# A change to a kernel

A Trainium2 kernel in Tile for eight cores. Each change is traced through the code before it is run; then its result is given, and at the end why.

## The inputs

From the reference program:

~~~python
D_MODEL = 1024
BATCH = 1
SEQ = 512
DEPTH = 1
GRID_W = 64
CTX_LEN = 256
N_BRANCH = 4
MIX_WIDTH = D_MODEL // N_BRANCH
POOL_WINDOWS = (2, 4, 8, 16)
POOL_GROUPS = len(POOL_WINDOWS)
FNET_GROUPS = 4
HYENA_ORDER = 2
HYENA_BANDS = 16
HYENA_POS_DIM = 1 + 2 * HYENA_BANDS
HYENA_FILTER_HIDDEN = 64
HYENA_DECAY_TARGET = 1e-2
HYENA_FAST_DECAY = 0.3
HYENA_SLOW_DECAY = 1.5
HYENA_DECAY_SHIFT = 0.05
SHORT_CONV = 3
NA_HEAD_DIM = 64
NA_HEADS = MIX_WIDTH // NA_HEAD_DIM
NA_WIN_H = 8
NA_WIN_W = 16
FFN_HIDDEN = 2816
EPS = 1e-6
NEG_INF = -1e30
POOL_OFF = 0
FNET_OFF = POOL_OFF + MIX_WIDTH
HYENA_OFF = FNET_OFF + MIX_WIDTH
NA_OFF = HYENA_OFF + 3 * MIX_WIDTH
GATE_OFF = NA_OFF + 3 * MIX_WIDTH
IN_WIDTH = GATE_OFF + N_BRANCH * D_MODEL
kernel_name = 'hybrid_pool_fnet_hyena_natten_dit_block'
~~~

The reference program's inputs, by name, type and shape, before any split over the cores:

~~~text
x: bfloat16 [1, 512, 1024]
c: bfloat16 [1, 1024]
ctx: bfloat16 [1, 256, 1024]
c_ctx: bfloat16 [1024]
w_mod: bfloat16 [1, 1024, 6144]
b_mod: bfloat16 [1, 6144]
norm1_g: bfloat16 [1, 1024]
norm2_g: bfloat16 [1, 1024]
w_in: bfloat16 [1, 1024, 6144]
pool_w: bfloat16 [1, 4, 64, 64]
pool_scale: bfloat16 [1, 256]
hyena_conv_w: bfloat16 [1, 3, 768]
hyena_conv_b: bfloat16 [1, 768]
hyena_filt_w1: bfloat16 [1, 33, 64]
hyena_filt_b1: bfloat16 [1, 64]
hyena_filt_w2: bfloat16 [1, 64, 64]
hyena_filt_b2: bfloat16 [1, 64]
hyena_filt_w3: bfloat16 [1, 64, 1024]
hyena_filt_b3: bfloat16 [1, 1024]
hyena_freq: bfloat16 [1, 64]
hyena_skip: bfloat16 [1, 2, 256]
na_rpb: bfloat16 [1, 4, 15, 31]
w_branch: bfloat16 [1, 4, 256, 1024]
w_out: bfloat16 [1, 1024, 1024]
ffn_w_up: bfloat16 [1, 1024, 5632]
ffn_conv_w: bfloat16 [1, 3, 2816]
ffn_conv_b: bfloat16 [1, 2816]
ffn_w_down: bfloat16 [1, 2816, 1024]
final_norm_g: bfloat16 [1024]
~~~

## The kernel

This version passes the check below. Parts that the changes do not touch are left out, as marked.

~~~python
import math
import ml_dtypes
import numpy as np
import concourse.bass as bass
from concourse import mybir
from concourse.libnrt import CoreAddress, get_dma_mask_from_physical
from concourse.replica_groups import logical_to_physical_core_id
BF = mybir.dt.bfloat16
F32 = mybir.dt.float32
AF = mybir.ActivationFunctionType
OP = mybir.AluOpType
ALL = ("core_a", "core_b", "hbm")
QUAD = ("core_a", "core_b")
D, L, C, EPS = 1024, 512, 256, 1e-6
FH = 2816
def input_shard_spec():
    return {
        "pool_w": (None, QUAD, None, "hbm"),
        "pool_scale": (None, ALL),
        "hyena_skip": (None, None, ALL),
        "na_rpb": (None, QUAD, None, None),
        "w_branch": (None, None, None, ALL),
        "w_out": (None, None, ALL),
        "ffn_w_down": (None, ALL, None),
        "ffn_conv_w": (None, None, ALL),
        "ffn_conv_b": (None, ALL),
    }
def _bf(a):
    return np.ascontiguousarray(np.asarray(a, np.float64).astype(np.float32)).astype(ml_dtypes.bfloat16)
def _f32(a):
    return np.ascontiguousarray(np.asarray(a, np.float64).astype(np.float32))
def _rows(a):
    n = a.shape[0] // 128
    return a.reshape(n, 128, a.shape[1]).transpose(1, 0, 2).reshape(128, -1)
def _tables():
    t = np.arange(L, dtype=np.float64)
# ... lines 37 to 39 left out
    tabs = {
# ... lines 41 to 43 left out
        "fS": _bf(_rows(-np.sin(fn[:, 0:256]))),
        "ident": _bf(np.eye(128)),
    }
    odd = th * np.outer(t, t + 0.5)
    tabs["kCS"] = _bf(np.concatenate([_rows(np.cos(odd[:, 0:256])), _rows(-np.sin(odd[:, 0:256]))], 1))
    tabs["blk"] = _f32(np.kron(np.eye(32), np.ones((4, 4))))
    c = np.arange(64, dtype=np.float64)
    ang = 2 * np.pi * np.outer(c, c) / 64
# ... lines 52 to 56 left out
    for gi, w in enumerate(wins):
        P = np.zeros((L, L))
# ... lines 59 to 72 left out
    sign = np.tile((-1.0) ** np.arange(128)[None, :, None], (8, 1, 1))
# ... lines 74 to 76 left out
    feats = np.concatenate([tt[:, None], np.cos(an), -np.sin(an)], 1)
    tabs["featsT"] = _f32(np.concatenate([feats.T, np.ones((1, L))], 0))
    q = np.arange(64)
    c0 = np.clip(q - 8, 0, 48)
    ok = (q[None, :] >= c0[:, None]) & (q[None, :] < c0[:, None] + 16)
    tabs["mask"] = _f32(np.tile(np.where(ok, 0.0, -1e30)[::-1], (2, 1)))
    tabs["flip"] = _bf(np.kron(np.eye(2), np.eye(64)[::-1]))
    return tabs
def kernel(tc, ins, outs):
    nc = tc.nc
    ET = mybir.EngineType
    with (
        tc.sbuf_pool(name="sb", bufs=1) as sb,
        tc.psum_pool(name="pmm", bufs=6) as pmm,
        tc.psum_pool(name="psc", bufs=1) as psc,
        tc.tile_pool(name="dr", bufs=1, space=bass.MemoryType.DRAM) as dr,
        tc.manual_schedule(engines={ET.PE, ET.Activation, ET.DVE, ET.Pool, ET.SP}),
    ):
        _body(tc, ins, outs, sb, pmm, psc, dr)
def _body(tc, ins, outs, sb, pmm, psc, dr):
    nc = tc.nc
    V, S, G, T = nc.vector, nc.scalar, nc.gpsimd, nc.tensor
    X = mybir.AxisListType.X
    pid = nc.partition_id()
    grp = pid // 2
    half = pid % 2
    hinv = (pid + 1) % 2
    tabs = {k: nc.inline_tensor(v, name="tab_" + k) for k, v in _tables().items()}
    out = outs[0]
    def mm():
        return pmm.tile([128, 512], F32, name="mm")
    def tpt():
        return mm()[:].bitcast(BF)
    def tile(shape, dt, name, tag=None):
        return sb.tile(shape, dt, name=name, tag=tag or name)
    dma = nc.sync.dma_start
    recent = []
    def big(dst, src, after=None):
        i = nc.sync.dma_start(dst, src)
        for d in [after] * (after is not None) + recent[-5:-4]:
            tc.add_manual_dep(
                i.ins, d.ins.name,
                mybir.DependencyInfo(mybir.DependencyClass.Sync, mybir.DependencyReason.DATA),
                reason="bulk loads in flight",
            )
        recent.append(i)
        return i
    mA = tile([128, 4], F32, "mA")
    mAe = tile([128, 8, 4], F32, "mAe")
    mB = tile([128, 4], F32, "mB")
    mBe = tile([128, 8, 4], F32, "mBe")
    yP, yF, yH = (tile([32, 512], BF, "y" + n) for n in "PFH")
    yN = tile([64, 256], BF, "yN")
    yPe, yFe, yHe = (tile([128, 2, 512], BF, "ye" + n) for n in "PFH")
    yNe = tile([128, 4, 256], BF, "yeN")
    mg = [tile([128, 256], BF, f"mg{i}") for i in range(2)]
    mge = [tile([128, 8, 256], BF, f"mge{i}") for i in range(2)]
    x1b = [tile([128, 256], BF, f"x1b{i}") for i in range(2)]
    xs = [tile([128, 256], BF, f"xs{i}") for i in range(2)]
    x1r = [tile([128, 8, 32], BF, f"x1r{i}") for i in range(2)]
    x1e = [tile([128, 8, 256], BF, f"x1e{i}") for i in range(2)]
    sq1 = [tile([1, 256], F32, f"sq1{i}") for i in range(2)]
    sqe = [tile([8, 256], F32, f"sqe{i}") for i in range(2)]
    rse = [tile([128, 8, 128], BF, f"rse{i}") for i in range(4)]
    og = [tile([128, 256], BF, f"og{i}") for i in range(2)]
    xt = tile([128, 2, 4, 64], BF, "xt")
    xe = [tile([128, 8, 256], BF, f"xe{i}") for i in range(2)]
    ctt = tile([128, 2, 4, 32], BF, "ctt")
    cte = tile([128, 8, 256], BF, "cte")
    wb_in = ins["w_branch"][0]
    bufs = [*xe, mAe, cte, mBe, yPe, yFe, yHe, yNe, *mge, *x1e, *sqe, *x1r, *rse]
    with tc.collective(replica_groups=[list(range(8))], shared_outs=[a[:] for a in bufs], sems=len(bufs) + 2) as cc:
        sems = list(cc.sems)
        ones = tile([128, 128], BF, "ones")
        V.memset(ones[:], 1.0)
        wsrc = tile([128, 512], BF, "wsrc")
        V.memset(wsrc[:], 0.0)
        tiny = tile([1, 2], F32, "tiny")
        V.memset(tiny[:], 0.0)
        c2 = tile([128, 2, 8], BF, "c2")
        S.activation(tiny[:, 1:2], tiny[:, 0:1], AF.Silu)
        S.dma_start(c2[:, 0, :], ins["c"][0].rearrange("(p k) -> p k", k=8))
        S.dma_start(c2[:, 1, :], ins["c_ctx"][:].rearrange("(p k) -> p k", k=8))
        wmod = ins["w_mod"][0].rearrange("(p k) n -> p k n", k=8)
        wA = tile([128, 8, 256], BF, "wA", "t2")
        xin = tile([128, 1024], BF, "xin", "t1")
        dma(xin[0:64], ins["x"][0, bass.ds(pid * 64, 64), :])
        dma(xin[64:96], ins["ctx"][0, bass.ds(pid * 32, 32), :])
        dma(wA[:], wmod[:, :, bass.ds(pid * 256, 256)])
        win = ins["w_in"][0].rearrange("(k p) n -> p k n", p=128)
        W1 = tile([128, 8, 416], BF, "W1", "t7")
        for s in range(3):
            big(W1[:, :, 32 * s:32 * s + 32], win[:, :, bass.ds(pid * 32 + 512 + 256 * s, 32)])
        feats = tile([34, 512], F32, "feats")
        dma(feats[:], tabs["featsT"][:, :])
        w1b = tile([34, 64], BF, "w1b")
        w2b = tile([65, 64], BF, "w2b")
        fqb = tile([65, 64], BF, "fqb")
        ident = tile([128, 128], BF, "ident")
        pra = tile([72, 128], BF, "pra")
        prb = tile([4, 128], BF, "prb")
        rpb = tile([15, 127], BF, "rpb")
        V.memset(rpb[:], 0.0)
        V.memset(prb[:], 0.0)
        G.dma_start(pra[0:48, :], ins["b_mod"][0].rearrange("(k p) -> k p", p=128))
        G.dma_start(pra[48:56, :], ins["norm1_g"][0].rearrange("(k p) -> k p", p=128))
        G.dma_start(pra[56:64, :], ins["norm2_g"][0].rearrange("(k p) -> k p", p=128))
        G.dma_start(pra[64:72, :], ins["final_norm_g"][:].rearrange("(k p) -> k p", p=128))
        cwv = ins["hyena_conv_w"][0].rearrange("j (s c) -> j s c", s=3)[:, :, bass.ds(pid * 32, 32)]
        G.dma_start(prb[0:3, 0:96].rearrange("j (s c) -> j s c", s=3), cwv)
        G.dma_start(rpb[:, 48:79], ins["na_rpb"][0, 0])
        S.dma_start(ident[:], tabs["ident"][:, :])
        prc = tile([4, 352], BF, "prc")
        dg = tile([97, 3, 96], BF, "dg")
        V.memset(dg[96:97], 0.0)
        dma(dg[96:97, 1, :].rearrange("a (s c) -> a s c", s=3), ins["hyena_conv_b"][:, :].rearrange("k (s c) -> k s c", s=3)[:, :, bass.ds(pid * 32, 32)])
        Mx = tile([128, 96], BF, "Mx")
        V.memset(Mx[:], 0.0)
# ... lines 195 to 205 left out
        B2 = tile([128, 1024], BF, "B2")
        fe = tile([128, 1], F32, "fe")
        V.memset(fe[:], EPS)
        def bcast(dst, src, pat, acq):
            sem = sems.pop(0)
            n = cc.remote_dma_broadcast_einops(dst, src, remote_sem=sem, **pat)
            cc.wait_inc(sem, n, acquire=[acq])
        AG = dict(repeat="R p f -> S p R f")
        YP = dict(repeat="R p s f -> S (R p) s f")
        def warm(n, w=512):
            ps = mm()
            for _ in range(n):
                T.matmul(ps[:, 0:w], ones[:], wsrc[:, 0:w], start=True, stop=True)
        cact = tile([128, 8, 2], BF, "cact")
        S.activation(cact[:].rearrange("p k w -> p w k"), c2[:], AF.Silu)
# ... lines 221 to 223 left out
        ss = tile([128, 4], F32, "ss")
        S.activation(junk[0:96], xin[0:96, 0:512], AF.Square, accum_out=ss[0:96, 0:1])
        S.dma_start(fqb[:], ins["hyena_freq"][0].partition_broadcast(65))
        S.dma_start(w1b[0:33], ins["hyena_filt_w1"][0])
# ... lines 228 to 236 left out
        for h in range(2):
            V.tensor_scalar(xn[0:96, 512 * h:512 * h + 512], xin[0:96, 512 * h:512 * h + 512], ss[0:96, 3:4], None, OP.mult)
            for k in range(4):
                T.transpose(tps[h][:, 96 * k:96 * k + 96], xn[0:96, 512 * h + 128 * k:512 * h + 128 * k + 128], ident[0:96, 0:96])
        tv = [t[:, 0:384].rearrange("p (k t) -> p k t", k=4) for t in tps]
        w3b = tile([65, 4, 32], BF, "w3b")
# ... lines 243 to 247 left out
        after = V.tensor_copy(xt[:, 1], tv[1][:, :, 0:64])
        bcast(xe[0][:], xt[:, 0].rearrange("p k t -> p (k t)"), AG, xe[0][:])
        psA = mm()
        for j in range(2):
            for k in range(8):
                T.matmul(psA[:, 2 * j:2 * j + 2], wA[:, k, 128 * j:128 * j + 128], cact[:, k, :], start=k == 0, stop=k == 7)
        V.tensor_copy(mA[:], psA[:, 0:4])
        bcast(mAe[:], mA[:], AG, mAe[:])
        bcast(xe[1][:], xt[:, 1].rearrange("p k t -> p (k t)"), AG, xe[1][:])
        S.activation(tiny[:, 1:2], tiny[:, 0:1], AF.Sin)
        for s in range(2):
# ... lines 259 to 261 left out
        decay = tile([128, 129], F32, "decay")
        dma(decay[:], tabs["decay"][bass.ds(pid, 1)].rearrange("a p f -> (a p) f"))
        sgn = decay[:, 128:129]
        big(W1[:, :, 352:416], win[:, :, bass.ds(grp * 64 + 1792, 64)])
# ... lines 266 to 277 left out
        def load_gate(b):
            for q in range(2):
                big(Wg[:, 4 * q:4 * q + 4, b, :], win[:, 4 * q:4 * q + 4, bass.ds(pid * 128 + 2048 + 1024 * b, 128)])
        load_gate(0)
        I2P = 1.0 / (2 * math.pi)
        MAGIC = 1.5 * 2.0 ** 23
# ... lines 284 to 286 left out
        def sin_reduce(ps):
            S.activation(yn[:], ps, AF.Identity, bias=magic[:, 0:1])
            V.scalar_tensor_tensor(yn[:], yn[:], MAGIC, ps, OP.subtract, OP.subtract)
        tpp = tpt()
        T.transpose(tpp[:, 0:72], pra[:], ident[0:72, 0:72])
        T.transpose(tpp[:, 72:76], prb[:], ident[0:4, 0:4])
        pc = tile([128, 76], F32, "pc")
        V.tensor_copy(pc[:], tpp[:, 0:76])
        bm, n1, n2, fg = pc[:, 0:48], pc[:, 48:56], pc[:, 56:64], pc[:, 64:72]
        warm(10)
        mAf = mAe[:].rearrange("p r (j w) -> p (r j) w", w=2)
        aX = tile([128, 8, 2], F32, "aX")
        bX = tile([128, 8, 2], F32, "bX")
        b2 = lambda ap: ap.unsqueeze(2).to_broadcast([128, 8, 2])
        gb1 = tile([128, 8], F32, "gb1")
        V.scalar_tensor_tensor(gb1[:], bm[:, 8:16], 1.0, n1, OP.add, OP.mult)
# ... lines 303 to 306 left out
        V.tensor_copy(ctt[:, 1], tv[1][:, :, 64:96])
        bcast(cte[:], ctt[:].rearrange("p h k t -> p (h k t)"), AG, cte[:])
        G.memset(h1[64:65, :], 1.0)
        G.memset(h2[64:65, :], 1.0)
# ... lines 311 to 315 left out
        rows = dr.tile([15, 127], BF, name="rows", addr_space="Local")
        G.dma_start(rows[:], rpb[:])
        G.dma_start(w3b[0:64], ins["hyena_filt_w3"][0].rearrange("k (s c) -> k s c", s=4)[:, :, bass.ds(pid * 32, 32)])
        G.dma_start(w3b[64:65], ins["hyena_filt_b3"][:, :].rearrange("k (s c) -> k s c", s=4)[:, :, bass.ds(pid * 32, 32)])
        G.dma_start(Mx[0:64, 0:32], ins["pool_w"][0, 0])
        G.dma_start(Mx[64:128, 32:96], tabs["fmix"][bass.ds(half, 1)].rearrange("a c n -> (a c) n"))
# ... lines 322 to 324 left out
        G.dma_start(skb[:], ins["hyena_skip"][0:1])
        bias = tile([128, 15, 64], BF, "bias")
        rv = rows[:]
        for h in range(2):
            dma(bias[64 * h:64 * h + 64], bass.AP(rv.tensor, rv.offset, [[1, 64], [127, 15], [1, 64]]))
        for h, lo in ((0, 0), (1, 64)):
            G.tensor_tensor(
                B2[64 * h:64 * h + 64, lo:lo + 960].rearrange("p (d c) -> p d c", d=15),
                bias[64 * h:64 * h + 64],
                mask[64 * h:64 * h + 64].unsqueeze(1).to_broadcast([64, 15, 64]),
                OP.add,
            )
# ... lines 337 to 347 left out
        xoc = tile([128, 4, 128], BF, "xoc")
        big(xoc[:], ins["x"][0].rearrange("(i p) n -> p i n", p=128)[:, :, bass.ds(pid * 128, 128)])
        load_gate(2)
        load_gate(3)
        wB = tile([128, 8, 512], BF, "wB")
        for q in range(4):
            big(wB[:, 2 * q:2 * q + 2, :], wmod[:, 2 * q:2 * q + 2, bass.ds(pid * 512 + 2048, 512)])
        wbr = tile([128, 3, 2, 128], BF, "wbr")
        big(wbr[:], wb_in[0:3].rearrange("b (p s) d -> p b (s d)", s=2))
        wup = ins["ffn_w_up"][0].rearrange("(k p) n -> p k n", p=128)
        Wup = tile([128, 8, 704], BF, "Wup", "t10")
        for q in range(2):
            for s in (1, 0):
                big(Wup[:, 4 * q:4 * q + 4, 352 * s:352 * s + 352], wup[:, 4 * q:4 * q + 4, bass.ds(pid * 352 + FH * s, 352)])
        MT = ((0, 128), (128, 128), (256, 96))
        hT = tile([128, 8, 512], BF, "hT", "t6")
        hcT = tile([128, 8, 256], BF, "hcT", "t5")
        def shift_scale(dst, src, k, w, eng):
            dv = dst[:, k, :].rearrange("p (r t) -> p r t", r=8)
            if eng is S:
                S.activation(dv, src, AF.Identity, bias=bX[:, k, w:w + 1], scale=aX[:, k, w:w + 1])
            else:
                V.tensor_scalar(dv, src, aX[:, k, w:w + 1], bX[:, k, w:w + 1], OP.mult, OP.add)
        for k in range(8):
            shift_scale(hT, xe[k // 4][:, :, 64 * (k % 4):64 * (k % 4) + 64], k, 0, S if k in (1, 5) else V)
        V.scalar_tensor_tensor(w1f[:], w1b[:], I2P, fqb[0:34], OP.mult, OP.mult)
        for j in range(3):
            V.tensor_scalar(dg[0:96, j, :], ident[0:96, 0:96], pc[0:96, 72 + j:73 + j], None, OP.mult)
        def proj(ps, lo, n):
            for k in range(8):
                T.matmul(ps, W1[:, k, lo:lo + n], hT[:, k, :], start=k == 0, stop=k == 7)
        gt = tile([128, 4, 512], BF, "gt", "t2")
        def gate(b, hf):
            ps = mm()
            hs = slice(256 * hf, 256 * hf + 256)
            for j in range(2):
                for k in range(8):
                    T.matmul(ps[:, 256 * j:256 * j + 256], Wg[:, k, b + j, :], hT[:, k, hs], start=k == 0, stop=k == 7)
                if j == 0:
                    yield
            S.activation(gt[:, b:b + 2, hs], ps[:].rearrange("p (j t) -> p j t", j=2), AF.Tanh, scale=0.5)
            yield
        psH = mm()
        proj(psH[0:96, :], 0, 96)
        psc0 = psc.tile([128, 2, 512], F32, name="sc")
        T.matmul(psc0[0:64, 0, :], w1f[:], feats[:], start=True, stop=True)
        S.copy(uH[0:96, 1:513], psH[0:96, :])
        S.activation(yn[:], psc0[0:64, 0, :], AF.Identity, bias=magic[:, 0:1])
        V.scalar_tensor_tensor(yn[:], yn[:], MAGIC, psc0[0:64, 0, :], OP.subtract, OP.subtract)
        V.scalar_tensor_tensor(w2f[:], w2b[:], I2P, fqb[:], OP.mult, OP.mult)
        S.activation(h1[0:64, :], yn[:], AF.Sin, scale=-2 * math.pi)
        psQ = mm()
        proj(psQ[:], 224, 128)
        qT = tile([64, 256], BF, "qT")
        kT = tile([64, 512], BF, "kT")
        psC = mm()
        for i in range(4):
            for j in range(3):
                T.matmul(psC[:, 96 * i:96 * i + 96], uH[:, 128 * i + j:128 * i + j + 128], dg[:, j, :], start=j == 0, stop=j == 2)
        T.matmul(psc0[0:64, 1, :], w2f[:], h1[:], start=True, stop=True)
        S.mul(qT[:], psQ[0:64, bass.ds(half * 256, 256)], 0.125)
        uz = tile([128, 4, 2, 32], BF, "uz")
# ... lines 410 to 415 left out
        sin_reduce(psc0[0:64, 1, :])
        S.activation(h2[0:64, :], yn[:], AF.Sin, scale=-2 * math.pi)
        psF0 = mm()
        proj(psF0[:], 96, 128)
        uPF = tile([128, 512], BF, "uPF")
        S.copy(uPF[:], psF0[:])
        psV = mm()
        for i in range(4):
            for k in range(8):
# ... lines 425 to 427 left out
        def ctx_cols(ks, eng):
            for k in ks:
                shift_scale(hcT, cte[:, :, 32 * k:32 * k + 32], k, 1, eng)
        ctx_cols(range(5), V)
        ps3 = mm()
        for i in range(4):
            T.matmul(ps3[:, 128 * i:128 * i + 128], h2[:, 128 * i:128 * i + 128], w3b[:].rearrange("k s c -> k (s c)"), start=True, stop=True)
        hr = tile([128, 4, 4, 32], BF, "hr")
        V.tensor_tensor(hr[:], ps3[:].rearrange("p (i s c) -> p i s c", i=4, s=4), decay[:, 0:128].rearrange("p (i c) -> p i c", i=4).unsqueeze(2).to_broadcast([128, 4, 4, 32]), OP.mult)
        hr5 = hr[:].rearrange("p i (o d) c -> p i o d c", o=2)
        hpm = tile([128, 4, 2, 2, 64], BF, "hpm")
        for n, op in enumerate((OP.add, OP.subtract)):
            V.tensor_tensor(hpm[:, :, n, 0].rearrange("p i (o c) -> p i o c", o=2), hr5[:, :, :, 0, :], hr5[:, :, :, 1, :], op)
        hf0 = hr5[0:1, 0, :, 0, :].unsqueeze(1).to_broadcast([1, 2, 2, 32])
        V.tensor_copy(hpm[0:1, 0, :, 0].rearrange("p s (o c) -> p s o c", o=2), hf0)
        V.tensor_scalar(hpm[:, :, :, 1], hpm[:, :, :, 0], sgn, None, OP.mult)
        psM = mm()
        for i in range(4):
            T.matmul(psM[:, 96 * i:96 * i + 96], uPF[:, 128 * i:128 * i + 128], Mx[:], start=True, stop=True)
        vm = tile([128, 4, 6, 32], BF, "vm")
        S.copy(vm[:, :, 0::2], psM[:, 0:384].rearrange("p (i s c) -> p i s c", i=4, s=3))
        ha = tile([128, 512], BF, "ha")
        S.activation(ha[:], hr[:].rearrange("p i s c -> p (i s c)"), AF.Abs)
        ctx_cols(range(5, 8), S)
        S.activation(vm[:, :, 3::2], vm[:, :, 2::2], AF.Copy, scale=sgn)
        def conv_fwd(z):
            psZ = mm()
            for s, tab in enumerate((hA, hB)):
                for ft in range(2):
                    lo = s * 128 + ft * 64
                    for i in range(4):
                        T.matmul(psZ[:, lo:lo + 64], tab[:, i, 128 * ft:128 * ft + 128], z[:, i, :], start=i == 0, stop=i == 3)
            return psZ
        def conv_mul(psZ, o):
            p1 = tile([128, 2, 128], F32, f"p1{o}", "p1")
            p2 = tile([128, 2, 128], F32, f"p2{o}", "p2")
            zv = psZ[:, 0:256].rearrange("p (s f c) -> p s f c", s=2, f=4)
            for a, p in ((0, p1), (1, p2)):
                V.tensor_tensor(p[:].rearrange("p s (f c) -> p s f c", f=4), zv, Kt[:, a, :, 32 * o:32 * o + 32].unsqueeze(1).to_broadcast([128, 2, 4, 32]), OP.mult)
            Y = tile([128, 2, 128], BF, f"Y{o}")
            V.tensor_tensor(Y[:, 0], p1[:, 0], p2[:, 1], OP.add)
            V.tensor_tensor(Y[:, 1], p1[:, 1], p2[:, 0], OP.subtract)
            return Y
        def conv_inv(Y, gate, dst):
            psI = mm()
            for i in range(4):
                for s, tab in enumerate((hA, hB)):
                    for ft in range(2):
                        T.matmul(psI[:, 64 * i:64 * i + 64], tab[:, ft, 128 * i:128 * i + 128], Y[:, s, 64 * ft:64 * ft + 64], start=s == 0 and ft == 0, stop=s == 1 and ft == 1)
            V.tensor_tensor(zt[:], psI[:, 0:256].rearrange("p (i h c) -> p i h c", i=4, h=2), gate, OP.mult)
            V.tensor_tensor(dst, zt[:, :, 0], zt[:, :, 1], OP.add)
# ... lines 479 to 508 left out
        xg = tile([128, 4, 2, 2, 32], F32, "xg")
        V.tensor_tensor(xg[:, :, :, 0], ux[:].rearrange("p i (o c) -> p i o c", o=2), rn[:].unsqueeze(1).to_broadcast([128, 4, 2, 32]), OP.mult)
        V.tensor_scalar(xg[:, :, :, 1], xg[:, :, :, 0], sgn, None, OP.mult)
        Kt = tile([128, 2, 4, 64], F32, "Kt")
        S.mul(Kt[:].rearrange("p s f c -> p (s f c)"), psK[:], 1.0 / 512)
        Y = conv_mul(psZ, 0)
        psX = mm()
        for k in range(8):
            T.matmul(psX[0:64, 0:256], W1[:, k, 288:352], hcT[:, k, :], start=k == 0, stop=k == 7)
# ... lines 518 to 524 left out
        S.copy(psf[:], psv[:])
        S.activation(yP[:], psP[0:32, :], AF.Identity, scale=psf[:, 0:1])
        bcast(yPe[:], yP[:].rearrange_multi_partition("(p s) f -> p s f", s=2), YP, yPe[:])
        S.activation(tiny[:, 1:2], tiny[:, 0:1], AF.Exp)
        z1 = tile([128, 4, 2, 32], BF, "z1")
        z2 = tile([128, 4, 32], BF, "z2")
        PT = tile([128, 6, 256], BF, "PT")
        def scores(t):
            sc = psc.tile([128, 2, 512], F32, name="sc")
            T.matmul(sc[:, 0, :], qT[:, 128 * t:128 * t + 128], kT[:], start=True, stop=False)
            T.matmul(sc[:, 0, :], flip[:], B2[:, bass.ds(hinv * 256 + (3 - 2 * t) * 64, 512)], start=False, stop=True)
            T.matmul(sc[:, 1, 0:256], qT[:, 128 * t:128 * t + 128], kcT[:], start=True, stop=True)
            scf = sc[:].rearrange("p b n -> p (b n)")[:, 0:768]
            nmx = tile([128, 1], F32, f"nmx{t}")
            V.tensor_reduce(nmx[:], scf, X, OP.max, negate=True)
            Pb = tile([128, 768], BF, f"Pb{t}")
            sm = tile([128, 1], F32, f"sm{t}")
            S.activation(Pb[:], scf, AF.Exp, bias=nmx[:, 0:1], accum_out=sm[:])
            return Pb, sm
        def soft(t, Pb, sm):
            V.reciprocal(sm[:], sm[:])
            V.tensor_scalar(Pb[:], Pb[:], sm[:, 0:1], None, OP.mult)
        def turn(t, Pb, eng):
            tp = tpt()
            for i in range(6):
                T.transpose(tp[:, 128 * i:128 * i + 128], Pb[:, 128 * i:128 * i + 128], ident[:])
            (S.copy if eng is S else V.tensor_copy)(PT[:, :, 128 * t:128 * t + 128], tp[:, 0:768].rearrange("p (i q) -> p i q", i=6))
        Pb0, sm0 = scores(0)
        g = gate(0, 0)
# ... lines 554 to 559 left out
        Y = conv_mul(psZ, 1)
        Pb1, sm1 = scores(1)
        psF = mm()
        for j in range(2):
            for n, (tab, lo) in enumerate(((fC, 2), (fS, 4))):
                for i in range(4):
                    T.matmul(psF[:, 64 * j:64 * j + 64], tab[:, i, 128 * j:128 * j + 128], vm[:, i, lo:lo + 2].rearrange("p h c -> p (h c)"), start=n == 0 and i == 0, stop=n == 1 and i == 3)
        yf = tile([128, 4, 32], BF, "yf")
        S.copy(yf[:].rearrange("p (h j) c -> p h j c", h=2), psF[:, 0:128].rearrange("p (j h c) -> p h j c", j=2, h=2))
# ... lines 569 to 576 left out
        for i in range(4):
            T.transpose(tpf[0:32, 128 * i:128 * i + 128], yf[:, i, :], ident[:])
        S.copy(yF[:], tpf[0:32, 0:512])
        bcast(yFe[:], yF[:].rearrange_multi_partition("(p s) f -> p s f", s=2), YP, yFe[:])
        tph = tpt()
        for i in range(4):
            T.transpose(tph[0:32, 128 * i:128 * i + 128], z2[:, i, :], ident[:])
        S.copy(yH[:], tph[0:32, 0:512])
        bcast(yHe[:], yH[:].rearrange_multi_partition("(p s) f -> p s f", s=2), YP, yHe[:])
        psO = mm()
        for i in range(6):
            T.matmul(psO[0:64, 0:256], vn[:, i, :], PT[:, i, :], start=i == 0, stop=i == 5)
        after = V.tensor_copy(yN[:], psO[0:64, 0:256])
        bcast(yNe[:], yN[:].rearrange_multi_partition("(p s) f -> p s f", s=4), YP, yNe[:])
        wout = tile([128, 8, 128], BF, "wout")
        for q in range(2):
            big(wout[:, 4 * q:4 * q + 4, :], ins["w_out"][0].rearrange("(k p) n -> p k n", p=128)[:, 4 * q:4 * q + 4, :], after)
        Wdn = tile([128, 3, 1024], BF, "Wdn", "t1")
        for m, (lo, n) in enumerate(MT):
            big(Wdn[0:n, m, :], ins["ffn_w_down"][0, lo:lo + n, :])
        blk = tile([128, 128], F32, "blk")
        dma(blk[:], tabs["blk"][:, :])
        tpx = tpt()
        for i in range(4):
            T.transpose(tpx[:, 128 * i:128 * i + 128], xoc[:, i, :], ident[:])
        for m, (lo, n) in enumerate(MT):
            T.transpose(tpx[0:n, 512 + 4 * m:516 + 4 * m], prc[:, lo:lo + n], ident[0:4, 0:4])
        xoT = tile([128, 512], F32, "xoT")
        S.copy(xoT[:], tpx[:, 0:512])
        cw = tile([128, 3, 4], F32, "cw")
        V.memset(cw[:], 0.0)
        for m, (lo, n) in enumerate(MT):
            V.tensor_copy(cw[0:n, m, :], tpx[0:n, 512 + 4 * m:516 + 4 * m])
        psB = mm()
        for j in range(4):
            for k in range(8):
                T.matmul(psB[:, j:j + 1], wB[:, k, 128 * j:128 * j + 128], cact[:, k, 0:1], start=k == 0, stop=k == 7)
        V.tensor_copy(mB[:], psB[:, 0:4])
        bcast(mBe[:], mB[:], AG, mBe[:])
        mbt = [tile([128, 4, 256], BF, f"mbt{hf}", ("t9", "t11")[hf]) for hf in range(2)]
        msum = [tile([128, 256], BF, f"msum{hf}") for hf in range(2)]
        def branch(hf, bs):
            hs = slice(256 * hf, 256 * hf + 256)
            pss = mm()
            for b in bs:
                ps = pss[:, 256 * (b - bs[0]):256 * (b - bs[0]) + 256]
                if b < 3:
                    ye = (yPe, yFe, yHe)[b]
                    for s in range(2):
                        T.matmul(ps, wbr[:, b, s, :], ye[:, s, hs], start=s == 0, stop=s == 1)
                else:
                    for s in range(4):
                        T.matmul(ps, wna[:, hf, s, :], yNe[:, s, :], start=s == 0, stop=s == 3)
            n = len(bs)
            m = mbt[hf]
            V.scalar_tensor_tensor(m[:, bs[0]:bs[0] + n, :], gt[:, bs[0]:bs[0] + n, hs], 1.0, pss[:, 0:256 * n].rearrange("p (b t) -> p b t", b=n), OP.add, OP.mult)
            if n == 2:
                V.tensor_tensor(msum[hf][:], m[:, 0, :], m[:, 1, :], OP.add)
            elif bs[0] == 2:
                V.tensor_tensor(msum[hf][:], msum[hf][:], m[:, 2, :], OP.add)
            else:
                V.tensor_tensor(mg[hf][:], msum[hf][:], m[:, 3, :], OP.add)
        def share_merged(hf):
            bcast(mge[hf][:], mg[hf][:], AG, mge[hf][:])
        modB = tile([128, 32], F32, "modB")
        sh2 = tile([128, 8], BF, "sh2")
# ... lines 643 to 648 left out
        UT = [(352 + lo, n) for lo, n in MT] + [(lo, n) for lo, n in MT]
        def mod_b():
            V.tensor_tensor(modB[:], mBe[:].rearrange("p r j -> p (r j)"), bm[:, 16:48], OP.add)
            V.tensor_copy(sh2[:], modB[:, 8:16])
            V.scalar_tensor_tensor(a2[:], modB[:, 16:24], 1.0, n2, OP.add, OP.mult)
            V.tensor_scalar(a2[:], a2[:], 32.0, None, OP.mult)
            V.tensor_scalar(g1h[:], modB[:, 0:8], 0.5, None, OP.mult)
            V.tensor_copy(g1o[:], g1h[:, bass.ds(pid, 1)])
            V.tensor_copy(a2o[:], a2[:, bass.ds(pid, 1)])
            V.tensor_tensor(ga2[:], g1o[:], a2o[:], OP.mult)
            V.tensor_scalar(xoa[:], xoT[:], a2o[:, 0:1], None, OP.mult)
        def residual(hf):
            ps = mm()
            hs = slice(256 * hf, 256 * hf + 256)
            for k in range(8):
                T.matmul(ps[:, 0:256], wout[:, k, :], mge[hf][:, k, :], start=k == 0, stop=k == 7)
            V.scalar_tensor_tensor(xs[hf][:], ps[:, 0:256], ga2[:, 0:1], xoa[:, hs], OP.mult, OP.add)
            bcast(x1e[hf][:], xs[hf][:], AG, x1e[hf][:])
            V.scalar_tensor_tensor(x1b[hf][:], ps[:, 0:256], g1o[:, 0:1], xoT[:, hs], OP.mult, OP.add)
            sqx = tile([128, 256], BF, f"sqx{hf}")
            V.tensor_tensor(sqx[:], x1b[hf][:], x1b[hf][:], OP.mult)
            return ps, sqx
        def squares(hf, ps, sqx):
            T.matmul(ps[0:1, 256:512], ones[:, 0:1], sqx[:], start=True, stop=True)
            V.tensor_copy(sq1[hf][:], ps[0:1, 256:512])
            bcast(sqe[hf][:], sq1[hf][:], dict(repeat="R p f -> S (R p) f"), sqe[hf][:])
        def own_x1(hf):
            src = x1b[hf][:].rearrange("p (s t) -> p s t", s=8)
            bcast(x1r[hf][:], src, dict(rearrange="R p S f -> S p R f"), x1r[hf][:])
        psb = []
        def shift_up(ms):
            if not psb:
                psb.append(mm())
            for m in ms:
                lo, n = UT[m]
                for k in range(8):
                    T.matmul(psb[0][0:n, m:m + 1], Wup[:, k, lo:lo + n], sh2[:, k:k + 1], start=k == 0, stop=k == 7)
# ... lines 686 to 708 left out
        for lo, n in ((0, 128), (2, 96), (3, 128), (5, 96)):
            w = 2 if n == 128 else 1
            V.tensor_copy(fb[0:n, lo:lo + w], psb[0][0:n, lo:lo + w])
        cb = tile([128, 3], F32, "cb")
# ... lines 713 to 725 left out
        def rstd(hf):
            hs = slice(256 * hf, 256 * hf + 256)
            ps = mm()
            for t in range(2):
                T.matmul(ps[:, t:t + 1], sqe[hf][:, 128 * t:128 * t + 128], onesF[0:8, 0:1], start=True, stop=True)
            V.tensor_scalar(rc[:, hf], ps[:, 0:2], D * EPS, None, OP.add)
            G.tensor_tensor(rc[:, hf], rc[:, hf], mhalf[:].to_broadcast([128, 2]), OP.pow)
            return ps
        def rspread(hf, ps):
            hs = slice(256 * hf, 256 * hf + 256)
            V.tensor_tensor(rd[:], ident[:].unsqueeze(1).to_broadcast([128, 2, 128]), rc[:, hf].unsqueeze(2).to_broadcast([128, 2, 128]), OP.mult)
            for t in range(2):
                T.matmul(ps[:, 256 + 128 * t:384 + 128 * t], onesF[:], rd[:, t], start=True, stop=True)
            S.copy(r2[:, hs], ps[:, 256:512])
        def up(hf, m):
            lo, n = UT[m]
            ps = mm()
            for k in range(8):
                T.matmul(ps[0:n, 0:256], Wup[:, k, lo:lo + n], x1e[hf][:, k, :], start=k == 0, stop=k == 7)
            return ps
        def span(hf):
            return ((0, 254), (254, 512))[hf]
        def g_norm(hf, m, ps):
            n = UT[m][1]
            hs = slice(256 * hf, 256 * hf + 256)
            a, b = span(hf)
            V.tensor_tensor(gp[0:n, m, 1 + hs.start:1 + hs.stop], ps[0:n, 0:256], r2[0:n, hs], OP.mult)
            S.activation(cu[0:n, m, a:b], gp[0:n, m, a:b], AF.Copy, scale=cw[0:n, m, 0:1])
            S.activation(ct[0:n, m, a:b], gp[0:n, m, a + 2:b + 2], AF.Copy, scale=cw[0:n, m, 2:3])
        def g_conv(hf, m):
            n = UT[m][1]
            a, b = span(hf)
            c1 = cu[0:n, m, a:b]
            V.scalar_tensor_tensor(c1, gp[0:n, m, a + 1:b + 1], cw[0:n, m, 1:2], c1, OP.mult, OP.add)
            V.tensor_tensor(c1, c1, ct[0:n, m, a:b], OP.add)
        def silu(hf, m):
            n = UT[m][1]
            a, b = span(hf)
            S.activation(sg[0:n, m, a:b], cu[0:n, m, a:b], AF.Silu, bias=cb[0:n, m:m + 1])
        def after_u(hf, m, ps):
            n = UT[m][1]
            hs = slice(256 * hf, 256 * hf + 256)
            V.tensor_tensor(cu[0:n, m, hs], ps[0:n, 0:256], r2[0:n, hs], OP.mult)
        def glu(m, a, b):
            n = UT[m][1]
            V.scalar_tensor_tensor(act[0:n, m, a:b], cu[0:n, 3 + m, a:b], fb[0:n, 3 + m:4 + m], sg[0:n, m, a:b], OP.add, OP.mult)
# ... lines 772 to 775 left out
        g0 += [up(0, 2)]
        own_x1(0)
        own_x1(1)
        g_norm(0, 0, g0[0])
        g_norm(0, 1, g0[1])
        squares(1, p1, sqx1)
        g_conv(0, 0)
        silu(0, 0)
        g_norm(0, 2, g0[2])
        g_conv(0, 1)
        silu(0, 1)
        u0 = [up(0, 3), up(0, 4)]
        pr = rstd(1)
        after_u(0, 3, u0[0])
        g_conv(0, 2)
        silu(0, 2)
        u0 += [up(0, 5)]
        rspread(1, pr)
        after_u(0, 4, u0[1])
        after_u(0, 5, u0[2])
        g1 = [up(1, 0)]
        glu(0, 0, 254)
        g1 += [up(1, 1), up(1, 2)]
        g_norm(1, 0, g1[0])
        glu(1, 0, 254)
        g_norm(1, 1, g1[1])
        g_conv(1, 0)
        silu(1, 0)
        glu(2, 0, 254)
        g_norm(1, 2, g1[2])
        g_conv(1, 1)
        silu(1, 1)
        glu(0, 254, 256)
        g_conv(1, 2)
        silu(1, 2)
        S.activation(tiny[:, 1:2], tiny[:, 0:1], AF.Sqrt)
        u1 = [up(1, 3), up(1, 4), up(1, 5)]
        after_u(1, 3, u1[0])
        glu(1, 254, 256)
        glu(2, 254, 256)
        glu(0, 256, 512)
        rsb = tile([128, 2, 8, 8, 32], BF, "rsb", "t6")
        def down(hf):
            hs = slice(256 * hf, 256 * hf + 256)
            for q in range(4):
                split = hf and q == 3
                pss = [mm(), mm()] if split else [mm()] * 2
                for j in range(2):
                    dt = 2 * q + j
                    for m, (lo, n) in enumerate(MT):
                        T.matmul(pss[j][:, 256 * j:256 * j + 256], Wdn[0:n, m, 128 * dt:128 * dt + 128], act[0:n, m, hs], start=m == 0, stop=m == 2)
                for j in range(2):
                    dt = 2 * q + j
                    src = pss[j][:, 256 * j:256 * j + 256].rearrange("p (s t) -> p s t", s=8)
                    if (q % 2 or not hf) and not (split and j == 0):
                        S.activation(rsb[:, hf, :, dt, :], src, AF.Copy, scale=modB[:, 24 + dt:25 + dt])
                    else:
                        V.tensor_scalar(rsb[:, hf, :, dt, :], src, modB[:, 24 + dt:25 + dt], None, OP.mult)
                if q % 2:
                    p = q // 2
                    src = rsb[:, hf, :, 4 * p:4 * p + 4, :].rearrange("p s j t -> p s (j t)")
                    bcast(rse[2 * hf + p][:], src, dict(rearrange="R p S f -> S p R f"), rse[2 * hf + p][:])
        down(0)
        after_u(1, 4, u1[1])
        glu(1, 256, 512)
        after_u(1, 5, u1[2])
        glu(2, 256, 512)
        down(1)
        xf = [tile([128, 2, 128], BF, f"xf{i}") for i in range(2)]
        sq2 = [tile([128, 2, 128], BF, f"sq2{i}") for i in range(2)]
        r3 = [tile([128, 2], F32, f"r3{i}") for i in range(2)]
        po, pq, pss = [mm(), mm()], [mm(), mm()], [mm(), mm()]
        fgb = fg.rearrange("p (q j) -> p j q", j=2).unsqueeze(2).to_broadcast([128, 2, 32, 4])
        def perm(a):
            return a[:].rearrange("p j (t q) -> p j t q", q=4)
        def total(hf, p):
            ps = pss[hf][:, 128 * p:128 * p + 128]
            T.matmul(ps, ident[:], x1r[hf][:, 4 * p:4 * p + 4, :].rearrange("p r t -> p (r t)"), start=True, stop=False)
            for r in range(8):
                T.matmul(ps, ident[:], rse[2 * hf + p][:, r, :], start=False, stop=r == 7)
        def pv(hf):
            return pss[hf][:, 0:256].rearrange("p (q j t) -> p j t q", q=4, j=2)
        def sq_sum(hf):
            S.activation(perm(sq2[hf]), pv(hf), AF.Square)
            for j in range(2):
                T.matmul(pq[hf][:, 0:1], sq2[hf][:, j], ones[:, 0:1], start=j == 0, stop=j == 1)
            V.tensor_copy(r3[hf][:, 0:1], pq[hf][:, 0:1])
            V.tensor_tensor(perm(xf[hf]), pv(hf), fgb, OP.mult)
        def finish(hf):
            T.matmul(pq[hf][:, 1:2], blk[:], r3[hf][:, 0:1], start=True, stop=True)
            for j in range(2):
                T.matmul(po[hf][:, 128 * j:128 * j + 128], xf[hf][:, j], ident[:], start=True, stop=True)
            S.activation(r3[hf][:, 1:2], pq[hf][:, 1:2], AF.Sqrt, scale=1.0 / D, bias=fe[:, 0:1])
            V.reciprocal(r3[hf][:, 1:2], r3[hf][:, 1:2])
            V.tensor_scalar(og[hf][:], po[hf][:, 0:256], r3[hf][:, 1:2], None, OP.mult)
        total(0, 0)
        total(0, 1)
        sq_sum(0)
        total(1, 0)
        finish(0)
        total(1, 1)
        sq_sum(1)
        finish(1)
        oge = mge
        osem = [sems.pop(), sems.pop()]
        for arm in tc.SwitchCoreId([mybir.EngineType.Pool], n=128):
            r = arm.logical % 8
            root = logical_to_physical_core_id(arm.logical - r, 0)
            def engines(k):
                return get_dma_mask_from_physical(logical_to_physical_core_id(arm.logical - r + k, 0), root)
            for hf in range(2):
                if r:
                    to = CoreAddress.from_physical(root)
                    cc.remote_dma(oge[hf][:, r], og[hf][:], remote_sem=osem[hf], pid=to.pnc, routing_id=to.rid, dma_engine_mask=engines(r))
                else:
                    cc.wait_inc(osem[hf], sum(engines(k).bit_count() for k in range(1, 8)), acquire=[oge[hf][:]])
    for hf in range(2):
        rows = out[0, 256 * hf:256 * hf + 256].rearrange("(r t) (q f) -> (t q) r f", r=8, q=4)
        S.dma_start(rows[:, 0], og[hf][:])
        dma(rows[:, 1:8], oge[hf][:, 1:8])
~~~

## The check

Each version is built for the chip and then run in the instruction-level simulator with its race detector on. The run must end, and the outputs must be finite and agree with the reference within bounds. A version can fail by a data race, a semaphore race, a deadlock, NaN or inf, wrong values, a read of memory that it has not written, or a refusal by the build. The simulator fills memory that was never written with NaN and refuses most reads of bytes that still belong to an earlier tile. Tile gives a tile its slot at its first write; tiles of one tag take their slots in the order in which the code first writes them, while other ready work may be reordered; a deadlock over slots is found when the kernel is built.

## Change 1, to the kernel above

~~~diff
--- before.py
+++ after.py
@@ -137,14 +137,14 @@
     x1e = [tile([128, 8, 256], BF, f"x1e{i}") for i in range(2)]
     sq1 = [tile([1, 256], F32, f"sq1{i}") for i in range(2)]
     sqe = [tile([8, 256], F32, f"sqe{i}") for i in range(2)]
-    rse = [tile([128, 8, 128], BF, f"rse{i}") for i in range(4)]
-    og = [tile([128, 256], BF, f"og{i}") for i in range(2)]
+    PIECES = ((0, 4), (4, 8)), ((0, 4), (4, 6), (6, 8))
+    rse = [[tile([128, 8, 32 * (b - a)], BF, f"rse{hf}{a}") for a, b in PIECES[hf]] for hf in range(2)]
     xt = tile([128, 2, 4, 64], BF, "xt")
     xe = [tile([128, 8, 256], BF, f"xe{i}") for i in range(2)]
     ctt = tile([128, 2, 4, 32], BF, "ctt")
     cte = tile([128, 8, 256], BF, "cte")
     wb_in = ins["w_branch"][0]
-    bufs = [*xe, mAe, cte, mBe, yPe, yFe, yHe, yNe, *mge, *x1e, *sqe, *x1r, *rse]
+    bufs = [*xe, mAe, cte, mBe, yPe, yFe, yHe, yNe, *mge, *x1e, *sqe, *x1r, *rse[0], *rse[1]]
     with tc.collective(replica_groups=[list(range(8))], shared_outs=[a[:] for a in bufs], sems=len(bufs) + 2) as cc:
         sems = list(cc.sems)
         ones = tile([128, 128], BF, "ones")
@@ -818,8 +818,7 @@
         def down(hf):
             hs = slice(256 * hf, 256 * hf + 256)
             for q in range(4):
-                split = hf and q == 3
-                pss = [mm(), mm()] if split else [mm()] * 2
+                pss = [mm(), mm()] if hf else [mm()] * 2
                 for j in range(2):
                     dt = 2 * q + j
                     for m, (lo, n) in enumerate(MT):
@@ -827,14 +826,14 @@
                 for j in range(2):
                     dt = 2 * q + j
                     src = pss[j][:, 256 * j:256 * j + 256].rearrange("p (s t) -> p s t", s=8)
-                    if (q % 2 or not hf) and not (split and j == 0):
+                    if j or not hf:
                         S.activation(rsb[:, hf, :, dt, :], src, AF.Copy, scale=modB[:, 24 + dt:25 + dt])
                     else:
                         V.tensor_scalar(rsb[:, hf, :, dt, :], src, modB[:, 24 + dt:25 + dt], None, OP.mult)
-                if q % 2:
-                    p = q // 2
-                    src = rsb[:, hf, :, 4 * p:4 * p + 4, :].rearrange("p s j t -> p s (j t)")
-                    bcast(rse[2 * hf + p][:], src, dict(rearrange="R p S f -> S p R f"), rse[2 * hf + p][:])
+                for i, (a, b) in enumerate(PIECES[hf]):
+                    if b == 2 * q + 2:
+                        src = rsb[:, hf, :, a:b, :].rearrange("p s j t -> p s (j t)")
+                        bcast(rse[hf][i][:], src, dict(rearrange="R p S f -> S p R f"), rse[hf][i][:])
         down(0)
         after_u(1, 4, u1[1])
         glu(1, 256, 512)
@@ -842,41 +841,43 @@
         glu(2, 256, 512)
         down(1)
         xf = [tile([128, 2, 128], BF, f"xf{i}") for i in range(2)]
-        sq2 = [tile([128, 2, 128], BF, f"sq2{i}") for i in range(2)]
+        sq2 = [tile([128, 8, 32], BF, f"sq2{i}") for i in range(2)]
         r3 = [tile([128, 2], F32, f"r3{i}") for i in range(2)]
-        po, pq, pss = [mm(), mm()], [mm(), mm()], [mm(), mm()]
+        pss, pq, po = [mm(), mm()], [mm(), mm()], [mm(), mm()]
         fgb = fg.rearrange("p (q j) -> p j q", j=2).unsqueeze(2).to_broadcast([128, 2, 32, 4])
         def perm(a):
             return a[:].rearrange("p j (t q) -> p j t q", q=4)
-        def total(hf, p):
-            ps = pss[hf][:, 128 * p:128 * p + 128]
-            T.matmul(ps, ident[:], x1r[hf][:, 4 * p:4 * p + 4, :].rearrange("p r t -> p (r t)"), start=True, stop=False)
+        def total(hf, i):
+            a, b = PIECES[hf][i]
+            ps = pss[hf][:, 32 * a:32 * b]
+            T.matmul(ps, ident[:], x1r[hf][:, a:b, :].rearrange("p r t -> p (r t)"), start=True, stop=False)
             for r in range(8):
-                T.matmul(ps, ident[:], rse[2 * hf + p][:, r, :], start=False, stop=r == 7)
-        def pv(hf):
-            return pss[hf][:, 0:256].rearrange("p (q j t) -> p j t q", q=4, j=2)
-        def sq_sum(hf):
-            S.activation(perm(sq2[hf]), pv(hf), AF.Square)
-            for j in range(2):
-                T.matmul(pq[hf][:, 0:1], sq2[hf][:, j], ones[:, 0:1], start=j == 0, stop=j == 1)
-            V.tensor_copy(r3[hf][:, 0:1], pq[hf][:, 0:1])
-            V.tensor_tensor(perm(xf[hf]), pv(hf), fgb, OP.mult)
+                T.matmul(ps, ident[:], rse[hf][i][:, r, :], start=False, stop=r == 7)
+            S.activation(sq2[hf][:, a:b].rearrange("p d t -> p (d t)"), ps, AF.Square)
+            qs = slice(a // 2, b // 2)
+            V.tensor_tensor(perm(xf[hf])[:, :, :, qs], pss[hf][:, 0:256].rearrange("p (q j t) -> p j t q", q=4, j=2)[:, :, :, qs], fgb[:, :, :, qs], OP.mult)
+        def sq_sum(hf, i):
+            for d in range(*PIECES[hf][i]):
+                T.matmul(pq[hf][:, 0:1], sq2[hf][:, d].unsqueeze(2).to_broadcast([128, 32, 4]), ones[:, 0:1], start=d == 0, stop=d == 7)
         def finish(hf):
-            T.matmul(pq[hf][:, 1:2], blk[:], r3[hf][:, 0:1], start=True, stop=True)
             for j in range(2):
                 T.matmul(po[hf][:, 128 * j:128 * j + 128], xf[hf][:, j], ident[:], start=True, stop=True)
-            S.activation(r3[hf][:, 1:2], pq[hf][:, 1:2], AF.Sqrt, scale=1.0 / D, bias=fe[:, 0:1])
+            S.activation(r3[hf][:, 1:2], pq[hf][:, 0:1], AF.Sqrt, scale=1.0 / D, bias=fe[:, 0:1])
             V.reciprocal(r3[hf][:, 1:2], r3[hf][:, 1:2])
-            V.tensor_scalar(og[hf][:], po[hf][:, 0:256], r3[hf][:, 1:2], None, OP.mult)
+            V.tensor_scalar(oge[hf][:, 0], po[hf][:, 0:256], r3[hf][:, 1:2], None, OP.mult)
+        oge = mge
         total(0, 0)
         total(0, 1)
-        sq_sum(0)
+        sq_sum(0, 0)
+        sq_sum(0, 1)
+        finish(0)
         total(1, 0)
-        finish(0)
         total(1, 1)
-        sq_sum(1)
+        sq_sum(1, 0)
+        sq_sum(1, 1)
+        total(1, 2)
+        sq_sum(1, 2)
         finish(1)
-        oge = mge
         osem = [sems.pop(), sems.pop()]
         for arm in tc.SwitchCoreId([mybir.EngineType.Pool], n=128):
             r = arm.logical % 8
@@ -886,10 +887,9 @@
             for hf in range(2):
                 if r:
                     to = CoreAddress.from_physical(root)
-                    cc.remote_dma(oge[hf][:, r], og[hf][:], remote_sem=osem[hf], pid=to.pnc, routing_id=to.rid, dma_engine_mask=engines(r))
+                    cc.remote_dma(oge[hf][:, r], oge[hf][:, 0], remote_sem=osem[hf], pid=to.pnc, routing_id=to.rid, dma_engine_mask=engines(r))
                 else:
                     cc.wait_inc(osem[hf], sum(engines(k).bit_count() for k in range(1, 8)), acquire=[oge[hf][:]])
     for hf in range(2):
         rows = out[0, 256 * hf:256 * hf + 256].rearrange("(r t) (q f) -> (t q) r f", r=8, q=4)
-        S.dma_start(rows[:, 0], og[hf][:])
-        dma(rows[:, 1:8], oge[hf][:, 1:8])
+        dma(rows, oge[hf][:])
~~~

### Trace

1. The hunks, in order.
 - Buffers: `PIECES` is added. `rse` becomes a list per half, two tiles `[128, 8, 128]` for half 0, then one of 128 and two of 64 columns for half 1. `og` goes. `bufs` takes `*rse[0], *rse[1]`.
 - `down`: half 1 takes two "mm" tiles per `q`. The ACT/DVE split becomes `if j or not hf`. The broadcasts follow `PIECES`.
 - Tail: `sq2` becomes `[128, 8, 32]`. `total` squares and scales per piece. `sq_sum` accumulates in `pq[hf][:, 0:1]` with a broadcast stationary operand. The `blk` matmul and `r3[:, 0:1]` go. `finish` writes `oge[hf][:, 0]`, which is `mge`.
 - Gather and output: the source is `oge[hf][:, 0]`. One SP DMA per half stores all eight rows.

2. Semaphores: does every `sems.pop(0)` still have one, with two left for `osem`? `bufs` counts xe 2, mAe, cte, mBe 3, the y tiles 4, mge 2, x1e 2, sqe 2, x1r 2, rse 5, which is 22, so 24 are made. The `bcast` calls are the same 22, rse giving 2 for half 0 and 3 for half 1. Two remain for `sems.pop()`. Each broadcast has its own semaphore, so no other increment can meet its wait.

3. Space: rse was 4 × 2048 = 8192 bytes per partition. It is now 3 × 2048 + 2 × 1024 = 8192. `og` frees 1024 and `sq2` stays at 512. The names rse00, rse04, rse10, rse14 and rse16 are distinct, so no tag is shared by accident.

4. Broadcasts in `down`, by hand. Half 0: `b == 2 * q + 2` holds at q=1 (b=4) and q=3 (b=8). Half 1: q=1 (b=4), q=2 (b=6), q=3 (b=8). At q=2, `rsb[:, 1, :, 4:6, :]` is `[128, 8, 2, 32]`. The j and t axes are contiguous and merge to 64, matching rse14. Blocks 4 and 5 were just written at q=2 by `V.tensor_scalar` (j=0) and `S.activation` (j=1). Every block is written before its piece is sent.
 Could the extra wait form a cycle? Each core sends rse14 before its own wait on it, and the send needs only its own `rsb`. No core waits for something a peer sends later.

5. PSUM slots: pmm has six. Around `down(0)` nothing changes: `u1[1]` and `u1[2]` are read by `after_u` before `down(1)`. In `down(1)` the tiles are q0a, q0b through q3a, q3b, and both tiles of each pair are evacuated before the next q. Thus q3a and q3b need two slots from the earlier pairs, all read already in code order.
 The tail writes first in the order pss0, pq0, po0, pss1, pq1, po1. The tiles that they replace all have their readers earlier. No first write needs a slot whose reader comes after it, so the in-order queues do not lock.

6. Accumulation bits. Does `start=True` in `total(1, 1)` harm columns 0:128 of pss1? The Trainium skill on PSUM says that a first matmul clears the bits of the whole bank for the written quadrants but not the data. The group of `total(1, 0)` ended at r == 7, so its data stays and nothing more is added to it.
 `pq[1][:, 0:1]` is one group over d = 0..7, left open across `total(1, 2)`. That call starts in pss1, another tile and so another bank. The intervening start cannot clear pq1's bits.

7. Reads beside writes in one bank. ACT squares `ps` and DVE multiplies the same columns, then TensorE writes the next piece in the same bank. These are accesses to one tile by different engines, which Tile serializes bank by bank. The DVE multiply has one PSUM input, `pss`; `fgb` comes from SBUF `pc`.
 Does the slice touch unwritten columns? Column is q·64 + j·32 + t. For (4, 6), `qs` is 2:3, hence columns 128:192, exactly 32a:32b. For (6, 8) it is 3:4 and 192:256. For (0, 4) it is 0:2 and 0:128. Both reads stay inside the written piece.

8. Shapes: `perm(xf[hf])[:, :, :, qs]` is `[128, 2, 32, |qs|]`, and so are the PSUM view and `fgb[:, :, :, qs]`. `sq2[hf][:, a:b]` merged has 32(b−a) columns like `ps`. `x1r[hf][:, a:b, :]` is channel blocks a to b, and `rse[hf][i][:, r, :]` holds the same blocks from core r. The sum over r and the residual agree block by block.

9. The sum of squares. Formerly each output partition (t, q) held the sum for two blocks, and `blk` added the four q of one t. Now the stationary operand is `sq2[hf][:, d].unsqueeze(2).to_broadcast([128, 32, 4])`: column 4t+q holds `sq2[p, d, t]`. Eight accumulated matmuls give sum over d and p of 8 × 128 = 1024 channels at each partition 4t+q. That equals the former result, so `scale=1.0 / D` still fits. `S.activation(..., pq[hf][:, 0:1], ...)` reads the column after the d == 7 matmul.
 Is the operand legal? It has 128 columns in two free dims, steps 1 and 0. The page on SBUF states that an operand is a start address with step and count pairs up to four dims, dim 0 being the partitions, and this form fits. A zero column step lies inside the range that the tensor engine page gives for fast weight load, but how the builder treats a stationary operand with two free dims is not stated. This remains the chief doubt about the build. The moving operand `ones[:, 0:1]` and the output `[128, 1]` agree with it.

10. Output transpose: `po[:, 128j + p]` at partition (t, q) is channel 256q + 128j + p. The result goes to `oge[hf][:, 0]`, 256 bf16, matching f = 256. `r3[hf][:, 1:2]` is written by Sqrt before `reciprocal` reads it; column 0 is neither written nor read. `blk` is loaded without a reader, which leaves no unmet wait.

11. Reuse of `mge[hf][:, 0]`. Who still needs those bytes? `residual(hf)` reads `mge[hf][:, k, :]` on the same core; the DVE write follows it in code, and Tile tracks that WAR. Core 0's earlier broadcast into slot 0 was acquired by its `wait_inc` before that read. Its source was `mg`, not `mge`.
 Could a remote write land on slot 0 later? The gather writes only `oge[hf][:, r]` with r from 1 to 7 on the root, 512 bytes each beyond slot 0. Does it land before the root has read its own merged data? Core r's `finish(hf)` needs the root's rse for that half. The root sends that after `up`, which needs x1e, which follows `residual(hf)` on the root. The chain orders it.

12. The gather source `oge[hf][:, 0]` is read after the DVE write in every nonzero arm. On the root the acquire of `oge[hf][:]` comes after the local DVE write in code and does not alter bytes; the final DMA follows both.

13. The final store: `rows` is `[(t q), 8, 256]`, with t step 1024 and q step 256, so the first axis merges to 128. `oge[hf][:]` is `[128, 8, 256]`. On cores other than the root, rows 1:8 hold merged data, initialised bytes, which the former `oge[hf][:, 1:8]` store also sent; row 0 carries the same value `og` had. No NaN byte is read.

14. Weighing. Counts, slots, columns and sums close. Lines partly left out (`_tables`) are not needed, since `_tables` is untouched here. The riskiest new access is the DVE write into `mge[hf][:, 0]`, closed by the read `mge[hf][:, k, :]` in `residual` and by the gather's index r ≥ 1. What remains is a refusal of the two-dim broadcast stationary operand. The forecast is that this version passes.

Verdict before the run: it passes the check (chance of passing: 82 in 100).

### Result

The version was refused by the build.

~~~text
AssertionError: matmul: the stationary operand (lhsT) lowers to [[256, 128], [1, 32], [0, 4]], which must be a [K, M] pattern with exactly one free dimension (got 3 dims including the partition dim); slice or rearrange lhsT so its free dims merge (the compiler back end: "RHS AP can only have one free dimension")
~~~

## Trying a fix

Step 9 found this fault: in `sq_sum`, `to_broadcast([128, 32, 4])` lowers to `[1, 32], [0, 4]`, whose steps cannot merge. The fourfold repeat must be stored, so the Square writes 128 contiguous columns per block; the 4096 bytes take tag "t2", as `gt` does.

~~~diff
--- before.py
+++ after.py
@@ -842,5 +842,5 @@
         down(1)
         xf = [tile([128, 2, 128], BF, f"xf{i}") for i in range(2)]
-        sq2 = [tile([128, 8, 32], BF, f"sq2{i}") for i in range(2)]
+        sq2 = tile([128, 2, 8, 32, 4], BF, "sq2", "t2")
         r3 = [tile([128, 2], F32, f"r3{i}") for i in range(2)]
         pss, pq, po = [mm(), mm()], [mm(), mm()], [mm(), mm()]
@@ -854,10 +854,10 @@
             for r in range(8):
                 T.matmul(ps, ident[:], rse[hf][i][:, r, :], start=False, stop=r == 7)
-            S.activation(sq2[hf][:, a:b].rearrange("p d t -> p (d t)"), ps, AF.Square)
+            S.activation(sq2[:, hf, a:b].rearrange("p d t q -> p (d t) q"), ps.unsqueeze(2).to_broadcast([128, 32 * (b - a), 4]), AF.Square)
             qs = slice(a // 2, b // 2)
             V.tensor_tensor(perm(xf[hf])[:, :, :, qs], pss[hf][:, 0:256].rearrange("p (q j t) -> p j t q", q=4, j=2)[:, :, :, qs], fgb[:, :, :, qs], OP.mult)
         def sq_sum(hf, i):
             for d in range(*PIECES[hf][i]):
-                T.matmul(pq[hf][:, 0:1], sq2[hf][:, d].unsqueeze(2).to_broadcast([128, 32, 4]), ones[:, 0:1], start=d == 0, stop=d == 7)
+                T.matmul(pq[hf][:, 0:1], sq2[:, hf, d].rearrange("p t q -> p (t q)"), ones[:, 0:1], start=d == 0, stop=d == 7)
         def finish(hf):
             for j in range(2):
~~~

Each stationary operand is now one run of 128 columns, with column 4t+q holding the square at t, so the sums stay as intended. The repeat moves to the input of the Square. Both halves fill 4096 bytes, the size of `gt`, whose printed readers stand in `branch`, likely called earlier. The remaining risks are an unseen later user of "t2" and a fault that the build refusal hid in the gather or the final store. Chance of passing: 82 in 100.

The patched version passed the check.

The run confirms that the stored fourfold repeat is accepted and agrees with the reference; the patched version was not run on a chip. The patch cures the fault and keeps the pieces. The try says too much in "Step 9 found this fault": step 9 named the operand as the chief doubt but judged that its form fits. Its "must be stored" is also too strong, since the kernel before the change stored no repeat and let the `blk` matmul put the sum on all four q. It gives up a 32-column `sq2` block for 128 written columns, and `sq2` now waits for the last use of the bytes under "t2". That `branch` is "likely called earlier" was a guess at left-out lines. The reader-less `blk` load could still go.

## Why change 1 failed

Two free dims such as these, with counts 32 and 4, merge only if the outer step equals the inner step times the inner count. For the repeated operand that is 1 against 0 × 4 = 0, so they stay two. The rule that a stationary operand has one free dim comes from the message. Before the change the operand was `sq2[hf][:, j]`, 128 adjacent columns, and `blk` afterwards added the four q of each t and put the sum on all four.

On a chip. The build refuses this version, so no program exists and nothing reaches a chip.

The trace in hindsight. Step 9 went wrong. It met the right operand and the right steps ("steps 1 and 0"), then said "this form fits" by citing the SBUF page on start address and step/count pairs. That page describes operands in general, and fitting it does not settle what the builder accepts as a stationary operand. The fast-weight-load range cited beside it speaks of one column step, and this operand has no single one. The step admitted that the builder's treatment was unknown, and step 14 still forecast a pass.

The printed code gave a hint: stationary operands elsewhere are plain slices or whole tiles with one free dim, such as `Wup[:, k, lo:lo + n]`, `ident[:]` and the former `sq2[hf][:, j]`. Among the printed ones only this one was broadcast. Testing whether steps 1 and 0 merge takes one line.

The counts in steps 2 and 3, 22 broadcasts and 8192 bytes, hold on recount. The trace named no second fault, and the patched version met none in the check.

To carry over. When a change hands `T.matmul` without `perf_mode=DoubleRow` a stationary operand with more than one free dim, for example one made by `unsqueeze`/`to_broadcast`, write out its step and count pairs and check that the free dims merge into one; if they do not, the build refuses the operand.
